# A change to a kernel

A Trainium2 kernel in Tile. Each change is traced through the code before it is run; then its result is given, and at the end why.

## The inputs

From the reference program:

~~~python
D_MODEL = 1024
BATCH = 1
SEQ = 256
DEPTH = 2
HEAD_DIM = 64
EPS = 1e-6
SWA_Q_HEADS = 8
SWA_KV_HEADS = 2
SWA_GROUP = SWA_Q_HEADS // SWA_KV_HEADS
WINDOW = 128
BLOCK = 128
SWA_WIDTH = SWA_Q_HEADS * HEAD_DIM
KV_WIDTH = SWA_KV_HEADS * HEAD_DIM
SSM_WIDTH = D_MODEL // 2
SSM_GROUP_CH = 16
SSM_GROUPS = SSM_WIDTH // SSM_GROUP_CH
SSM_STATE = 64
DT_MIN = 0.001
DT_MAX = 0.1
EVEN_IN = SWA_WIDTH + 2 * KV_WIDTH + SSM_WIDTH
EVEN_MIX = SWA_WIDTH + SSM_WIDTH
SB_HEADS = D_MODEL // HEAD_DIM
SB_WIDTH = SB_HEADS * HEAD_DIM
SB_BLOCK = 128
D_FF = -(-8 * D_MODEL // (3 * 256)) * 256
N_EVEN = (DEPTH + 1) // 2
N_ODD = DEPTH // 2
DEPTH_2 = 1
GLA_HEADS = 4
GLA_DK = 64
GLA_DV = 128
GLA_LOWRANK = 16
GLA_TAU = 16.0
GLA_CHUNK = 64
MOBA_HEADS = 8
MOBA_DH = 64
MOBA_BLOCK = 256
MOBA_TOPK = 3
MOBA_QCHUNK = 128
REL_BUCKETS = 32
REL_MAX_DIST = 128
MEM_LEN = 256
MEM_HEADS = 4
MEM_DH = 128
N_GROUPS = 4
EXPERTS_PER_GROUP = 8
N_EXPERTS = N_GROUPS * EXPERTS_PER_GROUP
def setup_inputs(seed=0):
    out = dict(first_inputs(seed))
    for name, value in second_inputs(seed + 1).items():
        if name != "x":
            out[name + "_2"] = value
    return out
def setup_inputs(seed=0):
    import zlib
    import numpy as np
    out = dict(_drawn_inputs(seed))
    spreads = {}
    factors = {'even_norm': 3.682,
     'q_norm': 5.761,
     'k_norm': 8.0,
     'sinks': 4.31,
     'ssm_a_re': 56.502,
     'ssm_c_im': 2.692,
     'ssm_b_glu': 8.0,
     'odd_norm': 2.729,
     'g_mem_2': 8.0,
     'g_mix_2': 3.109,
     'b_alpha_2': 3.601,
     'g_gla_head_2': 3.69,
     'g_cross_2': 8.0,
     'b_router_group_2': 28.896,
     'b_router_expert_2': 57.288,
     'g_final_2': 8.057,
     'g_moe_2': 8.0,
     'w_router_group_2': 2.77,
     'w_router_expert_2': 2.835}
    for name, (base, spread) in spreads.items():
        noise = np.random.default_rng([zlib.crc32(name.encode()), seed]).standard_normal(out[name].shape)
        drawn = base * np.exp(spread * noise) if base else spread * noise
        out[name] = __import__('jax').numpy.asarray(drawn.astype(out[name].dtype))
    for name, factor in factors.items():
        out[name] = (out[name] * factor).astype(out[name].dtype)
    return out
~~~

## The kernel

This version passes the check below. Parts that the changes do not touch are left out, as marked.

~~~python
import math
from contextlib import ExitStack
import numpy as np
import concourse.bass as bass
import concourse.tile as tile
from concourse import mybir
F32 = mybir.dt.float32
F32R = mybir.dt.float32r
BF16 = mybir.dt.bfloat16
I32 = mybir.dt.int32
AF = mybir.ActivationFunctionType
OP = mybir.AluOpType
AX = mybir.AxisListType
PSUM = bass.MemoryType.PSUM
P = 128
S = 256
D = 1024
EPS = 1e-6
NEG = -1e30
DFF = 2816
CAP = 64
# ... lines 22 to 37 left out
class K:
    def __init__(self, tc, a, out, stop=None):
        self.tc, self.nc, self.a, self.out, self.stop = tc, tc.nc, a, out, stop
        self.ctx = ExitStack()
        self.tg = 0
    def pool(self, name, bufs=1, ctx=None, **kw):
        if kw.get("space") != bass.MemoryType.DRAM:
            kw["reuse_waits"] = "tile"
        return (ctx or self.ctx).enter_context(self.tc.tile_pool(name=name, bufs=bufs, **kw))
# ... lines 47 to 52 left out
    def ps(self, name="ps"):
        return self.psum.tile([P, 512], F32, tag="ps", name=name)
# ... lines 55 to 59 left out
    def mm(self, out, lhsT, rhs, start, stop, **kw):
        self.lastmm = self.nc.tensor.matmul(out, lhsT, rhs, start=start, stop=stop, **kw).ins
# ... lines 62 to 66 left out
    def load(self, src):
        n1, n2 = src.shape[1], src.shape[2]
        w = self.wtile(n1, n2)
        self.nc.sync.dma_start(w, src)
        return w
    def wtile(self, n1, n2):
        self.nw += 1
        return self.wrot[self.nw % len(self.wrot)]().rearrange("p (a b) -> p a b", a=n1)
    def grow(self, name, nw, nh, nt, ctx=None):
        ctx = ctx or self.ctx
        keep = self.wrot, self.hrot, self.trot
# ... lines 78 to 85 left out
            self.hrot, self.nh = [lambda: pool.tile([P, 2048], F32R, tag="wh", name="wh")] * nh + self.hrot, -1
# ... lines 87 to 89 left out
        ctx = ExitStack()
        keep = self.wrot, self.hrot, self.nw, self.nh
# ... lines 92 to 94 left out
        self.wrot, self.hrot, self.nw, self.nh = self.wbase, self.hbase, -1, -1
# ... lines 96 to 126 left out
    def put_split(self, h, l, src, eng=None):
        return (self.nc.scalar.activation(h, src, AF.Copy).ins,
                (eng or self.nc.vector).tensor_tensor(l, src, h.bitcast(F32), op=OP.subtract).ins)
    def rsqrt(self, y, v, scale, pool, v2=None):
        V = self.nc.vector
# ... lines 132 to 140 left out
        V.tensor_scalar(yi, x.bitcast(I32), 1, None, op0=OP.arith_shift_right)
        V.tensor_scalar(xh, x, -0.5, None, op0=OP.mult)
        V.tensor_scalar(yi, yi, -1, 0x5F3759DF, op0=OP.mult, op1=OP.add)
        for _ in range(3):
# ... lines 145 to 151 left out
        return bass.AP(tensor=src.tensor, offset=src.offset, ap=[[0, P], [1, n]])
    def gain(self, src, q=None):
        g = self.gpool.tile([P, D], F32, tag="gain", name="gain")
        (q or self.nc.gpsimd).dma_start(g, self.bcast_row(src, D))
        return g
    def inv_rms(self, xt):
        ss = self.small.tile([P, 2], F32, tag="ss", name="ss")
        for c in range(2):
            junk = self.junkp.tile([P, 512], BF16, tag="junk", name="junk")
            self.nc.scalar.activation(junk, xt[:, c * 512:(c + 1) * 512], AF.Square, scale=1.0 / 32,
                                      accum_out=ss[:, c:c + 1])
        r = self.small.tile([P, 1], F32, tag="rstd", name="rstd")
        self.rsqrt(r, ss[:, 0:1], None, self.small, ss[:, 1:2])
        return r
    def xT_pair(self, name):
        return (self.xpool.tile([P, 8, S], F32R, tag="xTh", name=name + "h"),
                self.xpool.tile([P, 8, S], F32R, tag="xTl", name=name + "l"))
# ... lines 169 to 173 left out
    def gemm_ts(self, ps, halves, xp, cs=(0, 1)):
# ... lines 175 to 186 left out
    def ffn(self, x, i):
        nc, a = self.nc, self.a
        V = nc.vector
        wg, wu, wd = a["ffn_w_gate"][i], a["ffn_w_up"][i], a["ffn_w_down"][i]
# ... lines 191 to 196 left out
        nrm = self.norm = Norm(self, x, a["ffn_norm"][i], "fx")
        xp = nrm.xp
        yield
        with ExitStack() as ctx:
            acc = self.accs(ctx)
# ... lines 202 to 206 left out
            for j in range(n):
# ... lines 208 to 227 left out
                if 0 < j < n - 1:
                    piece = down(j - 1)
                    for t in range(2):
                        self.accumulate(acc, [piece], t, j == 1, False)
            self.nh = -1
            late = [down(n - 2), down(n - 1)]
            self.finish(x, acc, late, False)
    def ktiles(self, m):
        return [(m[0][:, k], m[1][:, k]) for k in range(m[0].shape[1])]
    def residual(self, x, acc, t, c):
        xs = x[:, t, c * 512:(c + 1) * 512]
        self.nc.vector.tensor_tensor(xs, xs, acc[t][c], op=OP.add)
    def accumulate(self, acc, pieces, t, first, last, cs=(0, 1)):
        ts = slice(t * P, (t + 1) * P)
        k = [(lhs[f], wp[f]) for lhs, wp in pieces for f in range(len(lhs))]
        for c in cs:
            cols = slice(c * 512, (c + 1) * 512)
            for i, ((lh, ll), (wh, wl)) in enumerate(k):
                self.mm3(acc[t][c], (lh[:, ts], ll[:, ts]), (wh[:, 0, cols], wl[:, 0, cols]),
                         first and i == 0, last and i == len(k) - 1)
    def out_proj(self, x, pieces, mp, skew=1, hooks=(), acc=None):
        ctx = ExitStack()
        acc = acc or self.accs(ctx)
        n = len(mp) // 2
        late = []
        for j in range(n):
# ... lines 254 to 256 left out
            if j < n - 1 - skew:
                for t in range(2):
                    self.accumulate(acc, [piece], t, j == 0, False)
            else:
                late.append(piece)
        self.finish(x, acc, late, len(late) == n)
        ctx.close()
    def finish(self, x, acc, late, first):
        self.norm = None
        self.pre_next()
        def done(t, c):
# ... lines 268 to 273 stand in the diff
        done(0, 0)
        done(0, 1)
        done(1, 0)
        self.accumulate(acc, late, 1, first, True, (1,))
        done(1, 1)
    def even(self, x):
        nc, a = self.nc, self.a
        ctx = ExitStack()
# ... lines 282 to 292 left out
        g = self.gain(a["even_norm"][0], nc.scalar)
# ... lines 294 to 297 left out
        for i in range(8):
            self.mm(warm[:, 0:P], self.ones, self.ones, True, True)
# ... lines 300 to 302 left out
        tu.append(self.load_cols(w, 1024))
        s5.load_rest()
        nrm = Norm(self, x, None, "ex", g=g)
        nrm.keep(s5.work().rearrange("p (t n) -> p t n", t=2))
        xp = nrm.xp
        for t in range(2):
            for c in range(2):
                nrm.part(t, c)
# ... lines 311 to 321 left out
        after = self.last[0]
# ... lines 323 to 333 left out
        for j in range(3):
# ... lines 335 to 344 left out
            pv = pq[j].rearrange("p (t h d) -> p t h d", t=2, d=64)
# ... lines 346 to 399 left out
        keep = self.hrot
        self.xgbuf = s5.work
# ... lines 402 to 423 left out
        ss = pool.tile([P, 2, 10], F32, tag="qss", name="qss")
        for t in range(2):
            for h in range(10):
                junk = self.junkp.tile([P, 512], BF16, tag="junk", name="junk")
# ... lines 428 to 461 left out
        self.last = self.put_split(mix[:, 0, :, ts], mix[:, 1, :, ts], o.rearrange("p (k n) -> p k n", k=4))
# ... lines 463 to 470 left out
        src = []
# ... lines 472 to 514 left out
        V = nc.vector
# ... lines 516 to 518 left out
        nrm = self.norm = Norm(self, x, a["odd_norm"][0], "ox")
        xp = nrm.xp
        yield
        ctx = ExitStack()
# ... lines 523 to 589 left out
                      acc=[[self.ps("acc") for _ in range(2)] for _ in range(2)])
        pctx.close()
        ctx.close()
    def stick(self, pp, q, k, v, mix, i):
        nc = self.nc
        V = nc.vector
# ... lines 596 to 603 left out
        nc.scalar.activation(e, e, AF.Exp, scale=-1.0)
        nc.scalar.activation(e, e, AF.Ln, bias=1.0)
        V.scalar_tensor_tensor(sp, zv, 0.0, e, op0=OP.max, op1=OP.add)
# ... lines 607 to 618 left out
        ps = z[:, 0]
        for par in range(2):
            pr = slice(64 * par, 64 * par + 64)
            hs = slice((2 * i + par) * 64, (2 * i + par) * 64 + 64)
# ... lines 623 to 625 left out
    def bias_table(self, tp, ctx):
        nc = self.nc
        bias = tp.tile([P, 8, 256], F32, name="bias")
        oh = self.b8("oh")
        val, oh = oh[0:8, 512:1024], oh[0:33, 0:512]
# ... lines 631 to 636 left out
        ps = self.pa("bt")
# ... lines 638 to 642 left out
        nc.gpsimd.dma_start(bias, bass.AP(tensor=dv.tensor, offset=dv.offset, ap=[[1, P], [512, 8], [1, 256]]))
        return bias
    def mixer(self, x):
        nc, a = self.nc, self.a
        V, G = nc.vector, nc.gpsimd
# ... lines 648 to 650 left out
        nrm = self.norm = Norm(self, x, a["g_mix_2"][0], "mx")
        xp = nrm.xp
        yield
        ctx = ExitStack()
        self.grow("m", 0, 0, 4, ctx)
        mp = self.pool("mix", 1, ctx)
# ... lines 657 to 671 left out
        pr = [self.ps("r") for _ in range(2)]
        for c in range(2):
            for j in range(2):
                self.gemm_ts(pr[j], w0[j], xp, (c,))
                if c + j == 0:
                    nrm.part(1, 1)
        r, R = nrm.both()
        Rb = R[:, None].to_broadcast([P, 2, S])
        for j in range(2):
            for t in range(2):
                nc.scalar.activation(rg[:, t, j * 256:(j + 1) * 256], pr[j][:, t * 256:(t + 1) * 256], AF.Silu,
                                     scale=r[:, t:t + 1])
        self.seg = mp.tile([P, 512], F32, name="seg")
        nc.gpsimd.memset(self.seg, 1.0)
        nc.gpsimd.memset(self.seg.rearrange("p (m c) -> p m c", c=64)[:, :, 0:1], 0.0)
        self.causal64 = mp.tile([P, 64], F32, name="causal64")
        nc.gpsimd.memset(self.causal64, 1.0)
        for g in range(2):
# ... lines 690 to 695 stand in the diff
        G.dma_start(bal, a["b_alpha_2"][0].rearrange("(f p) -> p f", p=P))
        wlr = mp.tile([P, 8, 16], F32)
        G.dma_start(wlr, w[:, 1536:1552].rearrange("(k p) n -> p k n", p=P))
        ggl = mp.tile([P, 512], F32)
        G.dma_start(ggl, bass.AP(tensor=a["g_gla_head_2"].tensor, offset=a["g_gla_head_2"].offset,
# ... lines 701 to 703 left out
        for j in range(2):
            ps = self.ps("gv")
            ts(ps, 512 + j * 256)
            for t in range(2):
                nc.scalar.activation(vg[:, t, j * 256:(j + 1) * 256], ps[:, t * 256:(t + 1) * 256], AF.Copy,
                                     scale=r[:, t:t + 1])
        for t in range(2):
            G.tensor_tensor(rg[:, t], rg[:, t], ggl, op=OP.mult)
        memn = self.mem_norm()
        next(memn)
        ps = self.ps("alr")
# ... lines 715 to 719 left out
        ps = self.ps("la")
# ... lines 721 to 724 left out
        for f in range(2):
            fs = slice(f * S, (f + 1) * S)
# ... lines 727 to 730 left out
        nc.scalar.activation(d1, d1, AF.Ln, bias=1.0)
        V.scalar_tensor_tensor(la, la, 0.0, d1, op0=OP.min, op1=OP.subtract)
        V.tensor_tensor_scan(cum, self.seg, la, 0.0, op0=OP.mult, op1=OP.add)
# ... lines 734 to 741 left out
        nc.scalar.activation(e2, d1, AF.Exp, scale=-1.0 / 16)
        nc.scalar.activation(e1, d1, AF.Exp, scale=1.0 / 16)
        nc.scalar.activation(e3, d2, AF.Exp, scale=-1.0 / 16)
        nc.scalar.activation(e4, cum, AF.Exp, scale=1.0 / 16)
        qb = self.b8("gqk").rearrange("p (i n) -> p i n", i=4)
        q, qs, ks, kl = [qb[:, i] for i in range(4)]
        V.scalar_tensor_tensor(two(q), two(psk[0]), 0.125, Rb, op0=OP.mult, op1=OP.mult)
        V.tensor_tensor(two(kr), two(psk[1]), Rb, op=OP.mult)
        V.tensor_tensor(ks, kr, e2, op=OP.mult)
        V.tensor_tensor(qs, q, e1, op=OP.mult)
        V.tensor_tensor(kl, kr, e3, op=OP.mult)
        V.tensor_tensor(q, q, e4, op=OP.mult)
        og = mp.tile([P, 2, 4, S], F32R, name="og")
        gla = self.gla(mp, q, qs, ks, kl, vg, rg, e4, og)
        bias = self.bias_table(op, octx)
# ... lines 757 to 808 left out
        keep = self.hrot
# ... lines 810 to 824 left out
        ps = self.pa("mo")
# ... lines 826 to 834 left out
        V = nc.vector
# ... lines 836 to 851 left out
        ps = self.pa("klT")
# ... lines 853 to 879 left out
        os_, sq = o[:, 0], o[:, 1]
# ... lines 881 to 900 left out
        ss = mp.tile([P, 8], F32, name="gss")
# ... lines 902 to 943 left out
    def mem(self, x):
        nc, a = self.nc, self.a
        V = nc.vector
# ... lines 947 to 951 left out
        nrm = self.norm = Norm(self, x, a["g_cross_2"][0], "cx")
        xp = nrm.xp
        yield
        self.nw = 0
        lq.append(self.load_cols(wq, 256))
        lv = [self.load_cols(wkv, 512 + j * 256) for j in range(2)]
        ctx = ExitStack()
        self.grow("ch", 0, 4, 0, ctx)
        mp = self.pool("mem", 1, ctx)
# ... lines 961 to 966 left out
        for j in range(2):
# ... lines 968 to 972 left out
            V.tensor_tensor(k[:, 2 * j:2 * j + 2], ps.rearrange("p (t n) -> p t n", t=2),
                            Rm[:, None].to_broadcast([P, 2, S]), op=OP.mult)
        wp = [[self.split(w[:, :, f * P:(f + 1) * P]) for f in range(2)] for w in lq]
        for j in range(2):
# ... lines 977 to 979 left out
            if j == 0:
                r, R = nrm.both()
            V.tensor_tensor(qT[:, 2 * j:2 * j + 2], ps.rearrange("p (t n) -> p t n", t=2),
                            R[:, None].to_broadcast([P, 2, S]), op=OP.mult)
        bp = self.b8_of(self.pool("memb", 2, ctx))
        att = [self.cross(mp, bp(), t, qT, k, v, om) for t in range(2)]
        for j in range(2):
# ... lines 987 to 991 left out
            for t in range(2):
                nc.scalar.activation(v[:, t, j * 256:(j + 1) * 256], ps[:, t * 256:(t + 1) * 256], AF.Copy,
                                     scale=rm[:, t:t + 1])
# ... lines 995 to 1001 left out
    def cross(self, pool, b, t, qT, k, v, om):
        ts = slice(t * P, (t + 1) * P)
# ... lines 1004 to 1007 left out
        pT = self.transpose_p(pool, b[:, 1024:], att, den, 4, S)
        yield
        ps = self.pa("co")
        for i, h in enumerate(self.parity(4)):
# ... lines 1012 to 1069 stand in the diff
        nc, a = self.nc, self.a
# ... lines 1071 to 1141 stand in the diff
            for t in range(2):
                for i in range(2):
                    e = 2 * p + i
                    V.tensor_scalar(ow[:, t, i * CAP:(i + 1) * CAP], io, rk[:, t, e:e + 1], Wt[:, t, e:e + 1],
                                    op0=OP.is_equal, op1=OP.mult)
            ps = self.ps("owT")
            for t in range(2):
                nc.tensor.transpose(ps[:, t * P:(t + 1) * P], ow[:, t], self.ident)
# ... lines 1150 to 1161 stand in the diff
                for c in range(2):
                    ch = [self.load(w[2 * p + i, c * 512:(c + 1) * 512, :].rearrange("(k p) n -> p k n", p=P))
                          for i in range(2)]
                    for k in range(4):
                        for i in range(2):
                            self.mm(ps[64 * i:64 * i + 64, :], xe[:, 4 * c + k, 64 * i:64 * i + 64],
# ... lines 1168 to 1217 stand in the diff
        V.tensor_copy(mi, mx)
        most = nc.values_load(mi, min_val=0, max_val=S)
        wg, wu, wd = (a[n][0] for n in ("w_exp_gate_2", "w_exp_up_2", "w_exp_down_2"))
        with tc.If(most > CAP):
# ... lines 1222 to 1228 stand in the diff
                for t in range(2):
                    for c in range(2):
# ... lines 1231 to 1251 stand in the diff
                                nc.scalar.activation(hT[:, f], hT[:, f], AF.Silu)
# ... lines 1253 to 1280 stand in the diff
    def consts(self):
        nc = self.nc
        cp = self.cpool
        self.ones = cp.tile([P, P], F32, name="ones")
        nc.vector.memset(self.ones, 1.0)
        self.ident = cp.tile([P, P], F32, name="ident")
        nc.gpsimd.memset(self.ident, 1.0)
        nc.gpsimd.affine_select(out=self.ident, in_=self.ident, pattern=[[-1, P]], compare_op=OP.is_equal,
                                fill=0.0, base=0, channel_multiplier=1)
# ... lines 1290 to 1296 stand in the diff
        a = self.a
# ... lines 1298 to 1303 stand in the diff
    def run(self):
        nc, a = self.nc, self.a
        self.cpool = self.pool("const")
        self.small = self.pool("small", 2)
        self.gpool = self.pool("gain", 1)
        self.junkp = self.pool("junk", 1)
        self.xpool = self.pool("xT", 1)
        self.nw = self.nh = self.nt = 0
        self.hold, self.low = [], None
        self.wrot, self.hrot, self.trot = [], [], []
        self.grow("a", 3, 4, 0)
        self.wbase, self.hbase, self.hbpool = self.wrot, self.hrot, self.hpool
        self.psum = self.pool("psum", 4, space=PSUM)
        x = self.cpool.tile([P, 2, D], F32, name="x")
        self.consts()
        self.nrm = self.pool("nrm", 1, side="right")
# ... lines 1320 to 1322 left out
        names = [name for name, _ in stages]
        stages = stages[:names.index(self.stop)] if self.stop in names else stages
        self.nexts = [s for _, s in stages]
# ... lines 1326 to 1330 left out
        self.trot = [self.b8_of(self.pool(f"bt{i}", 1, side="right")) for i in range(2)]
        self.xgbuf = self.trot[0]
        for _, stage in stages:
            if stage in self.nexts:
                self.pre_next()
            for _ in stage:
                pass
        if self.stop:
            if self.stop == "mem":
                self.memctx.close()
            for t in range(2):
                nc.sync.dma_start(self.out[0, t * P:(t + 1) * P, :], x[:, t])
        self.ctx.close()
# ... lines 1344 to 1362 stand in the diff
            k.nc.scalar.activation(self.xp[0][sl], pv, AF.Copy)
        else:
            ins = k.put_split(self.xp[0][sl], self.xp[1][sl], pv)
            if self.pool is k.nrm:
                k.hold = list(ins)
    def keep(self, xg):
        self.xg, self.kept = xg, True
    def rms(self):
        k, nc, pool = self.k, self.k.nc, self.pool
        V = nc.vector
        ss = pool.tile([P, 2, 2], F32, tag="nss", name="nss")
        for t in range(2):
            for c in range(2):
                junk = k.junkp.tile([P, 512], BF16, tag="junk", name="junk")
                nc.scalar.activation(junk, self.x[:, t, c * 512:(c + 1) * 512], AF.Square, scale=1.0 / 32,
                                     accum_out=ss[:, t, c:c + 1])
        V.tensor_tensor(ss[:, :, 0], ss[:, :, 0], ss[:, :, 1], op=OP.add)
# ... lines 1380 to 1385 stand in the diff
        dg = pool.tile([P, 2, P], F32, tag="ndg", name="ndg")
        V.tensor_tensor(dg, k.ident[:, None].to_broadcast([P, 2, P]), r[:, :, None].to_broadcast([P, 2, P]),
                        op=OP.mult)
        ps = k.ps("R")
        k.mm(ps[:, 0:S], k.ones, dg.rearrange("p t n -> p (t n)"), True, True)
        R = pool.tile([P, S], F32, tag="nR", name="nR")
        nc.scalar.activation(R, ps[:, 0:S], AF.Copy)
        return R
    def both(self):
        r = self.rms()
        return r, self.spread(r)
class S5:
# ... lines 1398 to 1409 left out
    def zeros(self):
        k, G = self.k, self.nc.gpsimd
        self.T = self.fp.tile([P, 2, 16, 64], F32, name="T")
        self.Q = self.fp.tile([P, 2, 16, 5, 32], F32, name="Q")
        G.memset(self.Q.rearrange("p c s k q -> p (c s k q)"), 0.0)
# ... lines 1415 to 1417 left out
    def load_b(self):
        nc, a = self.nc, self.k.a
        self.bn = self.r0[:, 1024:1536].rearrange("p (c s q) -> p c s q", c=2, s=16)
        for c, n in enumerate(("ssm_b_re", "ssm_b_im")):
            nc.sync.dma_start(self.bn[:, c], bass.AP(tensor=a[n].tensor, offset=a[n].offset,
# ... lines 1423 to 1439 left out
    def cmul(self, out, f, y, n):
        V = self.nc.vector
        t1 = self.tp.tile([P, n, 16], F32, tag="cm1", name="cm1")
        t2 = self.tp.tile([P, n, 16], F32, tag="cm2", name="cm2")
# ... lines 1444 to 1452 left out
        V = nc.vector
# ... lines 1454 to 1456 left out
        ps = k.pa("s5p")
# ... lines 1458 to 1464 left out
        V.tensor_tensor(th, ai, dt, op=OP.mult)
        V.tensor_tensor(adt, ar, dt, op=OP.mult)
# ... lines 1467 to 1485 left out
        den, t1, t2, t3 = sm("den"), cx("t1", 2), cx("t2", 2), cx("t3")
# ... lines 1487 to 1494 left out
        V.tensor_tensor(t1, t1, t2, op=OP.add)
# ... lines 1496 to 1504 left out
        V.tensor_tensor(self.mag4, mag, mag, op=OP.mult)
        V.tensor_tensor(self.mag4, self.mag4, self.mag4, op=OP.mult)
# ... lines 1507 to 1514 left out
        V, G = nc.vector, nc.gpsimd
# ... lines 1516 to 1548 left out
        V = nc.vector
# ... lines 1550 to 1562 left out
        self.D0 = k.gpool.tile([P, D], F32, tag="gain", name="D0").rearrange("p (s a) -> p s a", s=16)
# ... lines 1564 to 1567 left out
        self.cd = cd = sp.tile([P, 2, 16, 16], F32, name="cd")
# ... lines 1569 to 1578 left out
        ps = k.pa("s5d")
# ... lines 1580 to 1584 left out
        G = nc.gpsimd
        self.KT = k.xpool.tile([P, 16, 4, 32], F32, tag="xTh", name="KT")
        self.clear = G.memset(self.KT.rearrange("p s b q -> p (s b q)"), 0.0).ins
        self.ub = self.work()
        Q, cd, d2 = self.Q, self.cd, self.d2
# ... lines 1590 to 1636 left out
        self.pv, self.H = {}, {}
    def states_in(self, j):
        pv = self.k.ps("v").rearrange("p (c t a) -> p c t a", c=2, t=4)
# ... lines 1640 to 1642 left out
        self.pv[j] = pv
    def step(self, j):
        nc, k = self.nc, self.k
        V = nc.vector
# ... lines 1647 to 1649 left out
        A, Gs, H = w8[:, 0:2], w8[:, 2], w8[:, 3]
        rot = self.T[:, :, None, 4 * j:4 * j + 4].rearrange("p i c t a -> p i c (t a)").to_broadcast([P, 2, 2, 256])
        pv = self.pv[j].rearrange("p c t a -> p c (t a)")
# ... lines 1653 to 1676 left out
        V = nc.vector
# ... lines 1678 to 1730 left out
~~~

## The check

Each version is built for the chip and then run in the instruction-level simulator with its race detector on. The run must end, and the outputs must be finite and agree with the reference within bounds. A version can fail by a data race, a semaphore race, a deadlock, NaN or inf, wrong values, a read of memory that it has not written, or a refusal by the build. The simulator fills memory that was never written with NaN and refuses most reads of bytes that still belong to an earlier tile. Tile gives a tile its slot at its first write; tiles of one tag take their slots in the order in which the code first writes them, while other ready work may be reordered; a deadlock over slots is found when the kernel is built.

## Change 1, to the kernel above

~~~diff
--- before.py
+++ after.py
@@ -268,6 +268,8 @@
             self.residual(x, acc, t, c)
             if self.norm and (t, c) != (1, 1):
                 self.norm.part(t, c)
+                if self.norm.fast:
+                    self.norm.rms_part(t, c)
         for i, piece in enumerate(late):
             self.accumulate(acc, [piece], 0, first and i == 0, i == len(late) - 1)
         self.accumulate(acc, late, 1, first, True, (0,))
@@ -690,6 +692,7 @@
             pr = slice(64 * g, 64 * g + 64)
             nc.gpsimd.affine_select(out=self.causal64[pr], in_=self.causal64[pr], pattern=[[1, 64]],
                                     compare_op=OP.is_ge, fill=0.0, base=0, channel_multiplier=-1)
+        G.tensor_tensor(self.wr, self.wr, self.gcol[:, :, None].to_broadcast([P, 8, 36]), op=OP.mult)
         wau = mp.tile([16, 256], F32)
         G.dma_start(wau, a["w_alpha_up_2"][0])
         bal = mp.tile([P, 2], F32)
@@ -1012,58 +1015,55 @@
             for b in range(2):
                 self.mm(ps[:, h * P:(h + 1) * P], v[:, b, h * P:(h + 1) * P], pT[:, b, i], b == 0, b == 1)
         self.put_split(om[:, 0, :, ts], om[:, 1, :, ts], ps.rearrange("p (k n) -> p k n", k=4))
-    def first_of(self, pool, ge, seg, n):
+    def first_of(self, pool, ge, seg, n, name):
         V = self.nc.vector
         c = pool.tile([P, 2, n], F32, name="fo_c", tag=f"fo_c{n}")
-        o = pool.tile([P, 2, n], F32, name="fo_o", tag=f"fo_o{n}")
+        o = pool.tile([P, 2, n], F32, name=name)
         V.tensor_tensor_scan(c.rearrange("p t n -> p (t n)"), seg[:, 0:2 * n], ge.rearrange("p t n -> p (t n)"), 0.0,
                              op0=OP.mult, op1=OP.add)
         V.scalar_tensor_tensor(o, c, 1.0, ge, op0=OP.is_equal, op1=OP.mult)
         return o
-    def route(self, pool, lg, seg4, seg32):
+    def route(self, pool, lg, seg4, seg8):
         nc = self.nc
         V = nc.vector
         gl, el = lg[:, :, 0:4], lg[:, :, 4:36]
         def t2(name, *n):
             return pool.tile([P, 2, *n], F32, name=name)
+        def groups(m):
+            return m.rearrange("p t (g e) -> p t g e", g=4)
         def over(m, n):
-            return m[:, :, None].to_broadcast([P, 2, n])
-        gm, ngm, eg, gs = t2("gm"), t2("ngm"), t2("eg", 4), t2("gs")
+            return m[..., None].to_broadcast(list(m.shape) + [n])
+        m1, m2, gm = t2("m1", 4), t2("m2", 4), t2("gm")
+        e32, ge, em = t2("e32", 32), t2("ge", 4), t2("em", 32)
+        V.tensor_reduce(m1, groups(el), axis=AX.X, op=OP.max)
         V.tensor_reduce(gm, gl, axis=AX.X, op=OP.max)
-        ge = t2("ge", 4)
+        V.tensor_tensor(groups(e32), groups(el), over(m1, 8), op=OP.is_ge)
         V.tensor_tensor(ge, gl, over(gm, 4), op=OP.is_ge)
-        og = self.first_of(pool, ge, seg4, 4)
-        pen = t2("pen", 4)
-        V.tensor_scalar(pen, og, 1.0, -NEG, op0=OP.subtract, op1=OP.mult)
-        em = t2("em", 32)
-        V.tensor_tensor(em.rearrange("p t (g e) -> p t g e", g=4), el.rearrange("p t (g e) -> p t g e", g=4),
-                        pen[:, :, :, None].to_broadcast([P, 2, 4, 8]), op=OP.add)
-        m1, m2, e32 = t2("m1"), t2("m2"), t2("e32", 32)
-        V.tensor_reduce(m1, em, axis=AX.X, op=OP.max)
-        V.tensor_tensor(e32, em, over(m1, 32), op=OP.is_ge)
-        o1 = self.first_of(pool, e32, seg32, 32)
-        A, Wt = t2("A", 32), t2("Wt", 32)
-        V.scalar_tensor_tensor(em, o1, 2.0 * NEG, em, op0=OP.mult, op1=OP.add)
-        V.tensor_copy(A, o1)
-        V.tensor_reduce(m2, em, axis=AX.X, op=OP.max)
-        V.tensor_tensor(e32, em, over(m2, 32), op=OP.is_ge)
-        o2 = self.first_of(pool, e32, seg32, 32)
-        V.tensor_tensor(A, A, o2, op=OP.add)
+        o1 = self.first_of(pool, e32, seg8, 32, "o1")
+        og = self.first_of(pool, ge, seg4, 4, "og")
+        V.scalar_tensor_tensor(em, o1, 2.0 * NEG, el, op0=OP.mult, op1=OP.add)
+        V.tensor_reduce(m2, groups(em), axis=AX.X, op=OP.max)
+        V.tensor_tensor(groups(o1), groups(o1), over(og, 8), op=OP.mult)
+        V.tensor_tensor(groups(e32), groups(em), over(m2, 8), op=OP.is_ge)
+        o2 = self.first_of(pool, e32, seg8, 32, "o2")
+        V.tensor_tensor(groups(o2), groups(o2), over(og, 8), op=OP.mult)
+        A, Wt = pool.tile([P, 2, 32], BF16, name="A"), t2("Wt", 32)
+        V.tensor_tensor(A, o1, o2, op=OP.add)
         yield A
+        ngm, eg, gs = t2("ngm"), t2("eg", 4), t2("gs")
         V.tensor_scalar(ngm, gm, -1.0, None, op0=OP.mult)
         for t in range(2):
             nc.scalar.activation(eg[:, t], gl[:, t], AF.Exp, bias=ngm[:, t:t + 1], accum_out=gs[:, t:t + 1])
         V.reciprocal(gs, gs)
-        p2, d, w2 = t2("p2"), t2("d"), t2("w2")
+        p2, d = t2("p2", 4), t2("d", 4)
         V.tensor_tensor(p2, m2, m1, op=OP.subtract)
         nc.scalar.activation(p2, p2, AF.Exp)
         V.tensor_scalar(d, p2, 1.0, None, op0=OP.add)
         V.reciprocal(d, d)
-        V.tensor_tensor(d, d, gs, op=OP.mult)
-        V.tensor_tensor(w2, d, p2, op=OP.mult)
-        V.tensor_tensor(Wt, A, o2, op=OP.subtract)
-        V.tensor_tensor(Wt, Wt, over(d, 32), op=OP.mult)
-        V.tensor_tensor(o2, o2, over(w2, 32), op=OP.mult)
+        V.tensor_tensor(d, d, over(gs, 4), op=OP.mult)
+        V.tensor_tensor(p2, d, p2, op=OP.mult)
+        V.tensor_tensor(groups(Wt), groups(o1), over(d, 8), op=OP.mult)
+        V.tensor_tensor(groups(o2), groups(o2), over(p2, 8), op=OP.mult)
         V.tensor_tensor(Wt, Wt, o2, op=OP.add)
         yield Wt
     def moe(self, x):
@@ -1071,71 +1071,67 @@
         V = nc.vector
         wg, wu, wd = (a[n][0] for n in ("w_exp_gate_2", "w_exp_up_2", "w_exp_down_2"))
         xT = self.xpool.tile([P, 8, S], F32, tag="xTh", name="rT")
-        nrm = self.norm = Norm(self, x, a["g_moe_2"][0], None, [xT])
-        xg = self.trot[-1]().rearrange("p (t n) -> p t n", t=2)
-        nrm.keep(xg)
+        nrm = self.norm = Norm(self, x, None, None, [xT])
+        nrm.fast = True
         wr, br = self.wr, self.br
         yield
         ctx = ExitStack()
-        nw = 9
+        nw = 11
         wpool = self.pool("moew", nw, ctx)
-        rp = self.pool("moer", 2, ctx)
         mp = self.pool("moe", 1, ctx)
         b, hb = self.wbase[0], self.hbpool
-        self.wrot = ([lambda: self.xpool.tile([P, 2048], F32, tag="xTl", name="w")] + [b] * 3
-                     + [lambda: hb.tile([P, 2048], F32, tag="wh", name="w")] * 4
-                     + [lambda: wpool.tile([P, 2048], F32, tag="w", name="w")] * nw
-                     + [self.trot[0], lambda: self.xpool.tile([P, 2048], F32, tag="xTh", name="w")])
+        mw = [lambda: wpool.tile([P, 2048], F32, tag="w", name="w")] * nw
+        self.wrot = (self.trot + mw[:1] + [lambda: self.xpool.tile([P, 2048], F32, tag="xTl", name="w")] + [b] * 3
+                     + [lambda: hb.tile([P, 2048], F32, tag="wh", name="w")] * 4 + mw[1:]
+                     + [lambda: self.xpool.tile([P, 2048], F32, tag="xTh", name="w")])
         self.nw = -1
         io = mp.tile([P, CAP], F32)
-        nc.gpsimd.iota(io, pattern=[[1, CAP]], base=0, channel_multiplier=0, allow_small_or_imprecise_dtypes=True)
-        seg4 = mp.tile([P, 2, 4], F32)
-        seg32 = mp.tile([P, 2, 32], F32)
-        for q in (seg4, seg32):
+        nc.gpsimd.iota(io, pattern=[[1, CAP]], base=1, channel_multiplier=0, allow_small_or_imprecise_dtypes=True)
+        seg4 = mp.tile([P, 8], F32)
+        seg8 = mp.tile([P, 64], F32)
+        for q, n in ((seg4, 4), (seg8, 8)):
             nc.gpsimd.memset(q, 1.0)
-            nc.gpsimd.memset(q[:, :, 0:1], 0.0)
-        seg4, seg32 = [q.rearrange("p t n -> p (t n)") for q in (seg4, seg32)]
+            nc.gpsimd.memset(q.rearrange("p (m n) -> p m n", n=n)[:, :, 0:1], 0.0)
         lg = mp.tile([P, 2, 36], F32, name="lg")
         pl = [self.ps("rt") for _ in range(2)]
         for t in range(2):
             if t:
                 nrm.part(1, 1)
-                r = nrm.rms()
+                nrm.rms_part(1, 1)
             for k in range(8):
                 self.mm(pl[t][:, 0:36], xT[:, k, t * P:(t + 1) * P], wr[:, k], k == 0, k == 7)
+        r = nrm.r
         for t in range(2):
             V.scalar_tensor_tensor(lg[:, t], pl[t][:, 0:36], r[:, t:t + 1], br, op0=OP.mult, op1=OP.add)
-        routes = self.route(mp, lg, seg4, seg32)
+        routes = self.route(mp, lg, seg4, seg8)
         A = next(routes)
         ps = self.ps("rk")
-        for t in range(2):
-            self.mm(ps[:, t * 32:(t + 1) * 32], self.before, A[:, t], True, t == 0)
-        self.mm(ps[:, 32:64], self.ones, A[:, 0], False, True)
+        self.mm(ps[:, 0:64], self.before, A.rearrange("p t n -> p (t n)"), True, False)
+        self.mm(ps[:, 32:64], self.ones16, A[:, 0], False, True)
         rk = mp.tile([P, 2, 32], F32, name="rk")
         V.scalar_tensor_tensor(rk, ps[:, 0:64].rearrange("p (t n) -> p t n", t=2), 1.0, A, op0=OP.add, op1=OP.mult)
-        V.tensor_scalar(rk, rk, -1.0, None, op0=OP.add)
         pctx = ExitStack()
         acc = self.accs(pctx)
         def gather(p):
-            oh = rp.tile([P, 2, P], F32, tag="oh", name="oh")
+            oh = mp.tile([P, 2, P], F32, tag="oh", name="oh")
             for t in range(2):
                 for i in range(2):
                     e = 2 * p + i
                     V.tensor_scalar(oh[:, t, i * CAP:(i + 1) * CAP], io, rk[:, t, e:e + 1], r[:, t:t + 1],
                                     op0=OP.is_equal, op1=OP.mult)
-            xe = rp.tile([P, 8, P], F32, tag="xe", name="xe")
+            xe = mp.tile([P, 8, P], F32, tag="xe", name="xe")
             yield xe
+            n = 4 if p else 2
             for c in range(2):
                 ps = self.ps("xg")
                 for i in range(4):
                     k = 4 * c + i
                     for t in range(2):
-                        self.mm(ps[:, i * P:(i + 1) * P], xg[:, t, k * P:(k + 1) * P], oh[:, t], t == 0, t == 1)
-                pv = ps.rearrange("p (k n) -> p k n", k=4)
-                if c == 0:
-                    nc.scalar.activation(xe[:, 0:4], pv, AF.Copy)
-                else:
-                    V.tensor_copy(xe[:, 4:8], pv)
+                        self.mm(ps[:, i * P:(i + 1) * P], x[:, t, k * P:(k + 1) * P], oh[:, t], t == 0, t == 1)
+                for i in range(0, 4, n):
+                    ks = slice(4 * c + i, 4 * c + i + n)
+                    V.tensor_tensor(xe[:, ks], ps[:, i * P:(i + n) * P].rearrange("p (k n) -> p k n", k=n),
+                                    self.gcol[:, ks, None].to_broadcast([P, n, P]), op=OP.mult)
                 yield
         def scatter(p):
             ow = mp.tile([P, 2, P], F32, tag="ow", name="ow")
@@ -1150,12 +1146,15 @@
             ot = mp.tile([P, 2, P], F32, tag="ot", name="ot")
             V.tensor_copy(ot, ps[:, 0:256].rearrange("p (t n) -> p t n", t=2))
             return ot
-        gf = self.gain(a["g_final_2"])
         nxt = gather(0)
         xe = next(nxt)
         next(nxt)
         Wt = next(routes)
         for p in range(16):
+            last = p == 15
+            if last:
+                gf = self.final_gain()
+            y = self.gpool.tile([P, 2, 512], F32, tag="gain", name="y")
             hs = []
             for w in (wg, wu):
                 ps = self.ps("gu")
@@ -1168,50 +1167,82 @@
                                     ch[i][:, k], c == 0 and k == 0, c == 1 and k == 3)
                     next(nxt, None)
                 hs.append(ps)
-            s = mp.tile([P, 512], F32, tag="hs", name="hs")
+            s = y[:, 0]
             nc.scalar.activation(s, hs[0], AF.Silu)
             V.tensor_tensor(s, s, hs[1], op=OP.mult)
             ot = scatter(p)
-            if p < 15:
+            if not last:
                 nxt = gather(p + 1)
                 xe = next(nxt)
                 next(nxt)
                 next(nxt)
+            else:
+                self.tc.keep_in_program_order(nc.scalar.preload_act_table_set("sqrt_and_others"))
+                o, xo = self.wtile(2, D), self.wtile(2, D)
+                fin = Norm(self, xo, None, None, (), pool=mp)
             ps = self.ps("hT")
             for f in range(4):
                 nc.tensor.transpose(ps[:, f * P:(f + 1) * P], s[:, f * P:(f + 1) * P], self.ident)
             hT = mp.tile([P, 4, P], F32, tag="hT", name="hT")
             nc.scalar.activation(hT, ps.rearrange("p (f n) -> p f n", f=4), AF.Copy)
-            yp = [self.ps("y0"), self.ps("y1")]
-            for c in range(2):
-                ch = [self.load(wd[2 * p + i, c * 256:(c + 1) * 256, :].rearrange("(k p) n -> p k n", p=P))
-                      for i in range(2)]
-                for h in range(2):
-                    for k in range(2):
-                        for i in range(2):
-                            self.mm(yp[h][64 * i:64 * i + 64, :], hT[:, 2 * c + k, 64 * i:64 * i + 64],
-                                    ch[i][:, k, h * 512:(h + 1) * 512], c == 0 and k == 0, c == 1 and k == 1)
-            y = mp.tile([P, 2, 512], F32, tag="y", name="y")
-            nc.scalar.activation(y[:, 0], yp[0], AF.Copy)
-            V.tensor_copy(y[:, 1], yp[1])
-            for t in range(2):
-                for c in range(2):
-                    self.mm(acc[t][c], ot[:, t], y[:, c], p == 0, p == 15)
-        for t in range(2):
-            for c in range(2):
-                self.residual(x, acc, t, c)
+            for h in range(2):
+                cs = slice(h * 512, (h + 1) * 512)
+                ch = []
+                for i in range(2):
+                    src = wd[2 * p + i, :, cs].rearrange("(k p) n -> p k n", p=P)
+                    if last and h == 1 and i == 1:
+                        ch.append(self.wtile(4, 512))
+                        for k in range(4):
+                            nc.sync.dma_start(ch[i][:, k], src[:, k])
+                    else:
+                        ch.append(self.load(src))
+                yp = self.ps("y")
+                for k in range(4):
+                    for i in range(2):
+                        self.mm(yp[64 * i:64 * i + 64, :], hT[:, k, 64 * i:64 * i + 64], ch[i][:, k], k == 0, k == 3)
+                if h == 0 or last:
+                    nc.scalar.activation(y[:, h], yp, AF.Copy)
+                else:
+                    V.tensor_copy(y[:, h], yp)
+                for t in range(2):
+                    self.mm(acc[t][h], ot[:, t], y[:, h], p == 0, last)
+                    if last:
+                        V.tensor_tensor(xo[:, t, cs], x[:, t, cs], acc[t][h], op=OP.add)
+                        self.final(xo, gf, o, fin, t, h)
         pctx.close()
-        if not self.stop:
-            o = self.wtile(2, D)
-            self.final(x, gf, o)
-            self.spill(x, xg, nrm, r, rk, A, Wt, mp, gf, o)
+        self.spill(x, xo, nrm, r, rk, A, Wt, mp, gf, o)
         ctx.close()
-    def spill(self, x, xg, nrm, r, rk, A, Wt, mp, gf, o):
+    def final_gain(self):
+        nc = self.nc
+        w = self.wtile(2, D)
+        row = self.a["g_final_2"]
+        nc.sync.dma_start(w[0:1, 1], row.rearrange("(o n) -> o n", o=1))
+        for c in range(2):
+            cs = slice(c * 512, (c + 1) * 512)
+            ps = self.ps("gf")
+            self.mm(ps, self.ones[0:1], w[0:1, 1, cs], True, True)
+            nc.scalar.activation(w[:, 0, cs], ps, AF.Copy)
+        return w[:, 0]
+    def final(self, x, g, o, fin, t, c):
+        nc = self.nc
+        V = nc.vector
+        xs, gs, os_ = [[v[:, t, k * 512:(k + 1) * 512] if v is not g else v[:, k * 512:(k + 1) * 512]
+                        for k in range(2)] for v in (x, g, o)]
+        fin.rms_part(t, c)
+        if c == 0:
+            nc.gpsimd.tensor_tensor(os_[0], xs[0], gs[0], op=OP.mult)
+            return
+        r = fin.r[:, t:t + 1]
+        V.scalar_tensor_tensor(os_[1], xs[1], r, gs[1], op0=OP.mult, op1=OP.mult)
+        nc.scalar.activation(os_[0], os_[0], AF.Copy, scale=r)
+        for k in range(2):
+            nc.sync.dma_start(self.out[0, t * P:(t + 1) * P, k * 512:(k + 1) * 512], os_[k])
+    def spill(self, x, xo, nrm, r, rk, A, Wt, mp, gf, o):
         nc, a, tc = self.nc, self.a, self.tc
         V = nc.vector
         ps = self.ps("cnt")
         for t in range(2):
-            self.mm(ps[0:1, 0:32], self.ones[:, 0:1], A[:, t], t == 0, t == 1)
+            self.mm(ps[0:1, 0:32], self.ones16[:, 0:1], A[:, t], t == 0, t == 1)
         mx = mp.tile([1, 1], F32)
         mi = mp.tile([1, 1], I32)
         V.tensor_reduce(mx, ps[0:1, 0:32], axis=AX.X, op=OP.max)
@@ -1222,7 +1253,7 @@
             with tc.tile_pool(name="spd", bufs=1, space=bass.MemoryType.DRAM) as dp:
                 dw = dp.tile([P, 2, 32], F32, name="dw")
                 wv = mp.tile([P, 2, 32], F32, name="wv")
-                V.scalar_tensor_tensor(wv, rk, float(CAP), Wt, op0=OP.is_ge, op1=OP.mult)
+                V.scalar_tensor_tensor(wv, rk, float(CAP), Wt, op0=OP.is_gt, op1=OP.mult)
                 nc.sync.dma_start(dw, wv)
                 R = nrm.spread(r)
                 xT = self.wtile(8, S)
@@ -1231,21 +1262,25 @@
                         ps = self.ps("spT")
                         for i in range(4):
                             k = 4 * c + i
-                            nc.tensor.transpose(ps[:, i * P:(i + 1) * P], xg[:, t, k * P:(k + 1) * P], self.ident)
-                        nc.scalar.activation(xT[:, 4 * c:4 * c + 4, t * P:(t + 1) * P],
-                                             ps.rearrange("p (k n) -> p k n", k=4), AF.Copy)
+                            nc.tensor.transpose(ps[:, i * P:(i + 1) * P], x[:, t, k * P:(k + 1) * P], self.ident)
+                        ks = slice(4 * c, 4 * c + 4)
+                        V.tensor_tensor(xT[:, ks, t * P:(t + 1) * P], ps.rearrange("p (k n) -> p k n", k=4),
+                                        self.gcol[:, ks, None].to_broadcast([P, 4, P]), op=OP.mult)
                 hT = self.wtile(8, S)
                 hT, up = hT[:, 0:4], hT[:, 4]
+                cg = [self.wtile(4, 512) for _ in range(2)]
+                cd = [self.wtile(2, D) for _ in range(2)]
                 with tc.For_i(0, 32) as e:
                     we = mp.tile([P, 2, 1], F32, name="we")
                     nc.sync.dma_start(we, dw[:, :, bass.ds(e, 1)])
                     for i, w in enumerate((wg, wu)):
-                        ch = [self.load(w[bass.ds(e, 1), c * 512:(c + 1) * 512, :]
-                                        .rearrange("o (k p) n -> p (o k) n", p=P)) for c in range(2)]
+                        for c in range(2):
+                            nc.sync.dma_start(cg[c], w[bass.ds(e, 1), c * 512:(c + 1) * 512, :]
+                                              .rearrange("o (k p) n -> p (o k) n", p=P))
                         for f in range(4):
                             ps = self.ps("spg")
                             for k in range(8):
-                                self.mm(ps[:, 0:S], ch[k // 4][:, k % 4, f * P:(f + 1) * P], xT[:, k],
+                                self.mm(ps[:, 0:S], cg[k // 4][:, k % 4, f * P:(f + 1) * P], xT[:, k],
                                         k == 0, k == 7)
                             if i == 0:
                                 V.tensor_tensor(hT[:, f], ps[:, 0:S], R, op=OP.mult)
@@ -1253,28 +1288,21 @@
                             else:
                                 V.tensor_tensor(up, ps[:, 0:S], R, op=OP.mult)
                                 V.tensor_tensor(hT[:, f], hT[:, f], up, op=OP.mult)
-                    ch = [self.load(wd[bass.ds(e, 1), c * 256:(c + 1) * 256, :]
-                                    .rearrange("o (k p) n -> p (o k) n", p=P)) for c in range(2)]
+                    for c in range(2):
+                        nc.sync.dma_start(cd[c], wd[bass.ds(e, 1), c * 256:(c + 1) * 256, :]
+                                          .rearrange("o (k p) n -> p (o k) n", p=P))
                     for t in range(2):
                         for c in range(2):
                             y = self.ps("spy")
                             for f in range(4):
                                 self.mm(y, hT[:, f, t * P:(t + 1) * P],
-                                        ch[f // 2][:, f % 2, c * 512:(c + 1) * 512], f == 0, f == 3)
-                            xs = x[:, t, c * 512:(c + 1) * 512]
+                                        cd[f // 2][:, f % 2, c * 512:(c + 1) * 512], f == 0, f == 3)
+                            xs = xo[:, t, c * 512:(c + 1) * 512]
                             V.scalar_tensor_tensor(xs, y, we[:, t], xs, op0=OP.mult, op1=OP.add)
-                self.final(x, gf, o)
-    def final(self, x, g, o):
-        nc = self.nc
-        V = nc.vector
-        for t in range(2):
-            for c in range(2):
-                cs = slice(c * 512, (c + 1) * 512)
-                V.tensor_tensor(o[:, t, cs], x[:, t, cs], g[:, cs], op=OP.mult)
-            r = self.inv_rms(x[:, t])
-            nc.scalar.activation(o[:, t, 0:512], o[:, t, 0:512], AF.Copy, scale=r)
-            V.tensor_scalar(o[:, t, 512:], o[:, t, 512:], r, None, op0=OP.mult)
-            nc.sync.dma_start(self.out[0, t * P:(t + 1) * P, :], o[:, t])
+                fin = Norm(self, xo, None, None, (), pool=mp)
+                for t in range(2):
+                    for c in range(2):
+                        self.final(xo, gf, o, fin, t, c)
     def lazy(self, f, *a):
         yield
         f(*a)
@@ -1290,7 +1318,9 @@
     def late_consts(self):
         nc = self.nc
         cp = self.pool("late", side="right")
-        self.before = cp.tile([P, P], F32, name="before")
+        self.ones16 = cp.tile([P, P], BF16, name="ones16")
+        nc.gpsimd.memset(self.ones16, 1.0)
+        self.before = cp.tile([P, P], BF16, name="before")
         nc.gpsimd.memset(self.before, 1.0)
         nc.gpsimd.affine_select(out=self.before, in_=self.before, pattern=[[1, P]], compare_op=OP.is_gt,
                                 fill=0.0, base=0, channel_multiplier=-1)
@@ -1298,6 +1328,8 @@
         self.wr = cp.tile([P, 8, 36], F32, name="wr")
         nc.gpsimd.dma_start(self.wr[:, :, 0:4], a["w_router_group_2"][0].rearrange("(k p) n -> p k n", p=P))
         nc.gpsimd.dma_start(self.wr[:, :, 4:36], a["w_router_expert_2"][0].rearrange("(k p) n -> p k n", p=P))
+        self.gcol = cp.tile([P, 8], F32, name="gcol")
+        nc.gpsimd.dma_start(self.gcol, a["g_moe_2"][0].rearrange("(k p) -> p k", p=P))
         self.br = cp.tile([P, 36], F32, name="br")
         nc.gpsimd.dma_start(self.br[:, 0:4], self.bcast_row(a["b_router_group_2"][0], 4))
         nc.gpsimd.dma_start(self.br[:, 4:36], self.bcast_row(a["b_router_expert_2"][0], 32))
@@ -1344,19 +1376,21 @@
 class Norm:
     def __init__(self, k, x, g_row, name, xp=None, g=None, pool=None):
         self.k, self.x, self.pool = k, x, pool or k.nrm
-        self.g = k.gain(g_row) if g is None else g
+        self.g = k.gain(g_row) if g is None and g_row is not None else g
         self.xp = k.xT_pair(name) if xp is None else xp
         self.xg, self.kept = None, False
+        self.r, self.q, self.fast = None, [None, None], False
     def part(self, t, c):
         k = self.k
         cs = slice(c * 512, (c + 1) * 512)
-        if self.xg is None or (t, c) == (1, 1) and not self.kept:
-            self.xg = k.xgbuf().rearrange("p (t n) -> p t n", t=2)
         if self.g is not None:
+            if self.xg is None or (t, c) == (1, 1) and not self.kept:
+                self.xg = k.xgbuf().rearrange("p (t n) -> p t n", t=2)
             k.nc.vector.tensor_tensor(self.xg[:, t, cs], self.x[:, t, cs], self.g[:, cs], op=OP.mult)
+        xg = self.x if self.xg is None else self.xg
         ps = k.ps("psT")
         for i in range(4):
-            k.nc.tensor.transpose(ps[:, i * P:(i + 1) * P], self.xg[:, t, (4 * c + i) * P:(4 * c + i + 1) * P], k.ident)
+            k.nc.tensor.transpose(ps[:, i * P:(i + 1) * P], xg[:, t, (4 * c + i) * P:(4 * c + i + 1) * P], k.ident)
         sl = (slice(None), slice(4 * c, 4 * c + 4), slice(t * P, (t + 1) * P))
         pv = ps.rearrange("p (k n) -> p k n", k=4)
         if len(self.xp) == 1:
@@ -1380,6 +1414,24 @@
         r = pool.tile([P, 2], F32, tag="nr", name="nr")
         k.rsqrt(r, ss[:, :, 0], 1.0, pool)
         return r
+    def rms_part(self, t, c):
+        k, nc, pool = self.k, self.k.nc, self.pool
+        V = nc.vector
+        if self.r is None:
+            self.r = pool.tile([P, 2], F32, tag="nr", name="nr")
+        ss, y, v, u = (pool.tile([P, 1], F32, tag=f"q{n}{t}", name=f"q{n}{t}") for n in "syvu") if c == 0 else self.q[t]
+        self.q[t] = ss, y, v, u
+        junk = k.junkp.tile([P, 512], BF16, tag="junk", name="junk")
+        nc.scalar.activation(junk, self.x[:, t, c * 512:(c + 1) * 512], AF.Square, scale=1.0 / 32,
+                             accum_out=(ss, y)[c])
+        if c == 0:
+            V.tensor_scalar(ss, ss, EPS, None, op0=OP.add)
+            return
+        nc.scalar.activation(u, y, AF.Sqrt, bias=ss)
+        V.tensor_scalar(v, y, ss, -0.5, op0=OP.add, op1=OP.mult)
+        V.reciprocal(y, u)
+        V.tensor_scalar(u, y, y, v, op0=OP.mult, op1=OP.mult)
+        V.scalar_tensor_tensor(self.r[:, t:t + 1], u, 1.5, y, op0=OP.add, op1=OP.mult)
     def spread(self, r):
         k, nc, pool = self.k, self.k.nc, self.pool
         V = nc.vector
~~~

### Trace

**Step 1. Hunks in order.**
- `finish`: after `part(t, c)`, a norm with `fast` set also runs `rms_part(t, c)`.
- Mixer: `self.wr` is multiplied in place by `self.gcol` on GpSimd.
- `first_of`/`route`: the top two are taken per group, then masked by the chosen group; `A` becomes BF16.
- `moe` head: the norm has no gain; `moew` goes from 9 to 11 buffers; `wrot` is reordered; `io` counts from 1; `seg8` replaces `seg32`; `rp` is gone.
- `moe` loop: `gather` reads `x` and scales by `gcol`; `y` lives in tag `gain`; the down projection is cut by output columns; `xo` takes the residual.
- `final_gain`, `final` and `spill` are rewritten; `cg` and `cd` are preallocated.
- `late_consts`: BF16 `ones16` and `before`, and the new `gcol`.
- `Norm`: optional gain, and `rms_part`.

**Step 2. `rms_part` by hand.** At (0,0), `ss, y, v, u` come from four tags `qs0, qy0, qv0, qu0`; Square accumulates into `ss`, and EPS is added once. At (0,1), `self.q[0]` returns the same tiles and Square accumulates into `y`. Then u = sqrt(y+ss), v = -0.5(y+ss), y = 1/u, u = y·y·v, and r = (u+1.5)·y, a correct Newton step. Every tile is written before it is read. `finish` runs (0,0), (0,1), (1,0), and `moe` runs (1,1) before `r = nrm.r` is used. Both columns of `r` are therefore filled. Tag `nr` was last held by the statistics of `mem`, used before its `finish`; no cycle appears.

**Step 3. Does `part` without a gain read an unset `xg`?** `xg = self.x if self.xg is None else self.xg` selects `x`, and `residual(x, acc, t, c)` wrote that block just before. For other norms `self.g` is set, so the buffer path remains. `fast` defaults to False for them.

**Step 4. Who writes `gcol` and `wr` before the mixer?** Both are written by DMA in `late_consts`. The call to it is in lines left out, so its place before the mixer is not visible. All operands of the new `G.tensor_tensor` are in SBUF, so the GpSimd ban on PSUM does not bite. The layouts `(k p) n -> p k n` and `(k p) -> p k` agree. Logits become Σ x·g·w, scaled by r later, which matches the old value.

**Step 5. Route with numbers.** `seg8` is [P,64] with zeros at 0, 8, …, 56, and `seg[:, 0:2 * n]` with n=32 covers all 64. `seg4` is [P,8]. The scan restarts per group, and `(c == 1) * ge` marks the first maximum. `em` is `el` with the winner lowered by 2e30, which is finite, and `m2` is the second maximum. `o1` and `o2` are masked by `og`, so `A` has two ones per token. The weights are gs/(1+e) and gs·e/(1+e), with e = exp(m2−m1) per group. Could `o1` and `o2` share a slot? They now have different names, just as the `t2` tiles do; `fo_c32` is reused only after `o1` has been formed.

**Step 6. Rank matmuls.** `before` and `A` are both BF16, and zeros and ones are exact. The first matmul has start over columns 0:64; the second, without start, covers 32:64, where the written bits are set, so it adds. The PSUM page of the Trainium skill says that the flag ending a group acts like 0x0 and that a synchronised read in mid-group is allowed, so the missing stop on 0:32 changes no value. `rk` is 1-based and 0 where unselected; `io` starts at 1, so 0 never matches. `OP.is_gt` against 64 is the old zero-based `is_ge`.

**Step 7. `gather` with single buffers.** For p=0, `next(nxt)` fills xe[0:4] in two pieces of two; the call inside the first gate trip fills xe[4:8] before c=1 reads it. For p=7, all four pairs of gate and up loops have issued before `gather(8)` writes `oh` and `xe`. The old readers are earlier in code, so a wait ends. At p=15 no gather runs. `gcol[:, ks, None]` matches feature k·128+p. `x` is never written here, since the residual goes to `xo`.

**Step 8. `y` in tag `gain`.** Silu writes `y[:,0]` as `s`; the transposes read it; then `y[:,0]` is overwritten from `yp`. That is a tracked write after read. The next trip's `y` waits for the four `acc` matmuls of this trip, all earlier. `final_gain` takes no `gain` slot, so nothing holds it across the last trip.

**Step 9. Down projection and PSUM.** `src` is [P,4,512], and `hT[:, k, 64*i:64*i+64]` pairs with row block k. Starts for i=0 and i=1 hit partitions 0–63 and 64–127, which are different quadrants. Four `ps` slots serve hs (2), scatter, gather, hT and y in turn; `hs` is read before `scatter`. `acc[t][h]` starts at p=0 and is closed at p=15 before `xo` reads it.

**Step 10. Do held weight tiles collide?** `wrot` has 2+1+1+3+4+10+1 = 22 entries. Fifteen trips take 12 each, 180, so `gf` is entry 4. Gate and up take 5–12, `o` 13, `xo` 14, down 15–18. Spill takes 19, 20, 21, 0, 1, 2. That is 21 tiles, fewer than 22. Tag `w` has 11 slots; from entry 11 on it needs 2+2+4+2+1 = 11. `gf` sits in the tag of three with 5 and 6. `xo` and `o` are first written between the two halves of the down loads; they depend only on h=0, so ordering by first write gives no cycle.

**Step 11. `final_gain` and `final`.** The DMA writes `w[0:1, 1]`; a K=1 matmul with `ones[0:1]` copies the row to 128 partitions; ScalarE writes `w[:, 0]`. For each t, c=0 runs before c=1, so `q[t]` exists, and `os_[0]` is written before it is scaled. GpSimd reads `xo` and `gf`, both SBUF. The four one-k DMAs cover k=0..3 of the last chunk. `preload_act_table_set` concerns tables only; its builder is not shown.

**Step 12. Spill.** `xT` is transposed from the unchanged `x` times `gcol`, `xo` is accumulated, and a new `fin` in `mp` rewrites the statistics. `cg` [4,512] and `cd` [2,1024] match their sources; both are rewritten after their matmuls within a trip.

**Step 13. Space.** `moew` adds 16 KiB; halving `oh`/`xe` and removing `hs` and `y` give back about 11 KiB. The total cannot be formed from the printed lines.

**Step 14. Weighing.** No printed line leads to a fault. The remaining doubts are the place of `late_consts`, the space and the missing stop on columns 0:32. The riskiest new access is the hold of `gf`, `o` and `xo` through the last trip and spill; the 22 entries of `self.wrot` close it. The forecast is a pass.

Verdict before the run: it passes the check (chance of passing: 82 in 100).

### Result

The version passed the check.

## Why change 1 passed

A near version deadlocked:

~~~text
DeadlockException: Deadlock detected!
Tile nr_11496 (needed by I-11540, InstTensorScalarPtr from kernel.py::1434) is waiting for a slot of tag 'nr' (without tag= or offset=, a tile's tag is its name) of pool 'nrm' (bufs=1); all of that tag's slots are held by nr_9288.
If the tiles on a line above must be live at the same time, raise bufs= for their tag or give some of them another tag.
  line 1779, in kernel: with tile.TileContext(nc) as tc:
~~~

From that version to this one:

~~~diff
--- before.py
+++ after.py
@@ -1180,5 +1180,5 @@
                 self.tc.keep_in_program_order(nc.scalar.preload_act_table_set("sqrt_and_others"))
                 o, xo = self.wtile(2, D), self.wtile(2, D)
-                fin = Norm(self, xo, None, None, ())
+                fin = Norm(self, xo, None, None, (), pool=mp)
             ps = self.ps("hT")
             for f in range(4):
@@ -1300,5 +1300,5 @@
                             xs = xo[:, t, c * 512:(c + 1) * 512]
                             V.scalar_tensor_tensor(xs, y, we[:, t], xs, op0=OP.mult, op1=OP.add)
-                fin = Norm(self, xo, None, None, ())
+                fin = Norm(self, xo, None, None, (), pool=mp)
                 for t in range(2):
                     for c in range(2):
~~~

The easiest place to break is the slot of `nr`. `rms_part` takes `self.r = pool.tile([P, 2], F32, tag="nr", name="nr")` from the norm's pool, and `self.pool` is `pool or k.nrm`, a pool with one slot per tag.

The router's `nrm.r` lives long: `gather` reads it, and `spill` still reads it in `R = nrm.spread(r)`. The final norm first writes its own `r` at `p == 15`, when `self.final(xo, gf, o, fin, t, h)` reaches `h == 1`. That comes before `spill` in the code.

In the near version both norms used `nrm`. The second `nr` waited for a slot whose last reader stands behind it. The message fits: `nr_11496`, needed by an `InstTensorScalarPtr`, waits for tag `nr` of pool `nrm` (bufs=1), held by `nr_9288`. The writer is likely `V.scalar_tensor_tensor(self.r[:, t:t + 1], u, 1.5, y, ...)`.

`fin = Norm(self, xo, None, None, (), pool=mp)` gives the final norm its own `nr` slot in `mp`. The later `fin` inside `spill` can reuse it, because the first `fin.r` was last read in the loop. The rule comes from the code and the message: a slot is freed only after its tile's last accessor, here a reader.

On a chip. No chip run of this version is shown, and a pass in the simulator leaves that open.

The trace in hindsight. The forecast was right, but no step closed the real risk. Step 2 tested `nr` only for the router's norm against `mem`. Step 12 saw "a new `fin` in `mp`" without asking what `pool=mp` protects, and step 14 ranked `gf`, `o` and `xo` as riskiest. The overlap of `nrm.r` with the first `fin.r` went untested.

Recounted and right: 22 rotation entries, 180 mod 22 = 4, 21 late tiles, 11 slots of `w`, and 16 KiB added against 11 given back. Two sentences are too wide, without effect on the forecast. Step 3 says that other norms have `self.g` set, but both `fin` norms have no gain; they never call `part`; and the norm of `mem_norm`, in lines left out, sets its gain to None before it calls `part`, on its kept `xg`. Step 12 says that `cg` and `cd` are both rewritten after their matmuls within a trip; that holds for `cg`, while `cd` is loaded once per trip, before its matmuls.

The pass settles the space and the order of `late_consts`, which rested on left-out lines. It also shows that the checker accepts the missing stop on columns 0:32, here where the matmul on 32:64 of the same bank has the stop.

To carry over. When a change makes a second instance of a helper that allocates by a fixed tag, check whether the first instance's tile is still read after the second's first write, conditional branches included. If so, and that read cannot run before the second's first write, one slot cannot serve both.
